# A change to a kernel

A Trainium2 kernel in raw Bass. Each change is traced through the code before it is run; then its result is given, and at the end why.

## The inputs

From the reference program:

~~~python
D_MODEL = 1024
BATCH = 1
SEQ = 256
DEPTH = 1
HEAD_DIM = 64
N_HEADS = D_MODEL // HEAD_DIM
N_FOX_HEADS = N_HEADS // 2
N_SB_HEADS = N_HEADS - N_FOX_HEADS
FOX_WIDTH = N_FOX_HEADS * HEAD_DIM
SB_WIDTH = N_SB_HEADS * HEAD_DIM
MIX_WIDTH = FOX_WIDTH + SB_WIDTH
IN_COLS = 3 * FOX_WIDTH + N_FOX_HEADS + 3 * SB_WIDTH
D_FF = ((8 * D_MODEL // 3 + 127) // 128) * 128
CONV_WIDTH = 3
BLOCK_Q = 128
EPS = 1e-6
DEPTH_2 = 2
N_MIXERS = 2
N_HEADS_2 = 8
HEAD_DIM_2 = D_MODEL // N_HEADS_2
ATTN_WIDTH = N_HEADS_2 * HEAD_DIM_2
BLOCK = 256
TOPK_BLOCKS = 3
QUERY_CHUNK = 32
D_FF_2 = int(math.ceil((8 * D_MODEL / 3) / 256) * 256)
N_ATTN_LAYERS = (DEPTH_2 + 1) // 2
N_CONV_LAYERS = DEPTH_2 // 2
_drawn_inputs = setup_inputs
def setup_inputs(seed=0):
    out = dict(first_inputs(seed))
    for name, value in second_inputs(seed + 1).items():
        if name != "x":
            out[name + "_2"] = value
    return out
def setup_inputs(seed=0):
    import zlib
    import numpy as np
    out = dict(_drawn_inputs(seed))
    spreads = {}
    factors = {'conv_b': 4.444, 'norm_mix_2': 4.657, 'norm_ffn_2': 6.76, 'q_gain_2': 8.0, 'k_gain_2': 8.0}
    for name, (base, spread) in spreads.items():
        noise = np.random.default_rng([zlib.crc32(name.encode()), seed]).standard_normal(out[name].shape)
        drawn = base * np.exp(spread * noise) if base else spread * noise
        out[name] = __import__('jax').numpy.asarray(drawn.astype(out[name].dtype))
    for name, factor in factors.items():
        out[name] = (out[name] * factor).astype(out[name].dtype)
    return out
~~~

## The kernel

This version passes the check below. Parts that the changes do not touch are left out, as marked.

~~~python
from contextlib import ExitStack
import concourse.bass as bass
from concourse import mybir
F32 = mybir.dt.float32
F32R = mybir.dt.float32r
ACT = mybir.ActivationFunctionType
ALU = mybir.AluOpType
AX = mybir.AxisListType
P = 128
T = 256
D = 1024
KT = D // P
# ... lines 13 to 25 left out
ADA = 24
ADA_W = 2048
# ... lines 28 to 54 left out
PIECES = ((0, 0, 15), (0, 16, 31), (0, 32, 47), (1, 0, 15), (1, 16, 31), (1, 32, 39), (1, 40, 47))
def at(const, step, i):
    return const if i is None else i * step + const
def heads_at(plan, c, h):
    return [head for head, slot in enumerate(plan) if slot == (c, h)]
def cols(const, step, i, size):
    return slice(const, const + size) if i is None else bass.ds(i * step + const, size)
def model_kernel(nc, x, attn_norm_g, w_in, forget_bias, fox_out_g, sb_out_g, w_out, ffn_norm_g, w_up,
# ... lines 63 to 65 left out
    with ctx:
# ... lines 67 to 77 left out
        ada_acc = sb("ada_acc", [P, 3, ADA_W])
# ... lines 79 to 87 left out
        ones = sb("ones", [P, P])
# ... lines 89 to 96 left out
        before = sb("before", [P, 2, P])
# ... lines 98 to 165 left out
        x_tok = ada_acc[:, 0, :].rearrange("p (t n) -> p t n", n=D)
        gate_row, gate_diag = ada_acc[:, 1, 0:D], ada_acc[:, 1, D:2 * D].rearrange("p (k n) -> p k n", n=P)
        o_sb = ada_acc[:, 2, :].rearrange("p (t n) -> p t n", n=D)
        bank = [ctx.enter_context(nc.psum_tensor(f"bank{n}", [P, 512], F32)) for n in range(8)]
# ... lines 170 to 178 left out
        ada_red = sem("ada_red")
        mod_done = sem("mod_done")
# ... lines 181 to 239 left out
        qk_a = sem("qk_a")
# ... lines 241 to 289 left out
        def rows(a, k=None):
            a = a if k is None else a[:, k, :]
# ... lines 292 to 301 left out
        def _(sp):
# ... lines 303 to 332 left out
            for n, (_, col) in enumerate(order1):
# ... lines 334 to 341 left out
            for n, (_, col) in enumerate(order2):
# ... lines 343 to 347 left out
            for n, (_, col) in enumerate(order3):
# ... lines 349 to 359 left out
        def _(pool):
            pool.memset(ident[:], 0.0).then_inc(consts, 1)
            pool.memset(ones[:], 1.0).then_inc(consts, 1)
# ... lines 363 to 381 left out
            for l in range(2):
                for s in range(3):
# ... lines 384 to 386 left out
                    if l:
                        pool.wait_ge(ada_red, s + 1)
                        pool.memset(ada_acc[:, s, :], 0.0).then_inc(ada_zero, 1)
                    first = ADA * l + 8 * s
                    if first == 0:
                        for n in range(3):
                            pool.memset(ada_acc[:, n, :], 0.0).then_inc(ada_zero, 1)
# ... lines 394 to 398 left out
                        for n, (pad, value) in enumerate(((q_pad, 1.0), (k_fox, 0.0), (k_pad, 0.0))):
                            for half in range(2):
                                if n or half:
                                    pool.wait_ge(pad_set, 2 * n + half)
                                pool.memset(pad[64 * (1 - half):64 * (2 - half), half:8:2, :], value).then_inc(pad_set, 1)
                    with pool.Fori(int(first == 0), 4) as i:
                        for j in range(2):
                            pool.wait_ge(ada_used, at(first + j - 1, 2, i))
                            fetch(j, i)
        @block.scalar
        def _(act):
# ... lines 410 to 424 left out
            def norm(n, m=None, shift=None, late=None):
                if late is not None:
# ... lines 427 to 436 left out
                if m is None:
                    return
                for j in range(4):
                    act.wait_ge(hx_ready, 8 * m + 2 * j + 2)
                    if shift is None:
# ... lines 442 to 474 left out
            def down_layer(c0):
# ... lines 476 to 482 left out
                if c0 == DOWN1:
                    act.wait_ge(final_sq_r, 1)
                    for k in range(KT):
                        act.activation(both_gain[:, k, :], ones[:], ACT.Identity, bias=eps[:], scale=final_sq[:, k:k + 1]
# ... lines 487 to 636 left out
            def head_rms(n):
                a, y = (h_a[:], h_y[:]) if n % 2 == 0 else (q_rms[:, 0, :], q_rms[:, 1, :])
                act.wait_ge(qk_a, n + 1)
# ... lines 640 to 642 left out
            def attend2(c, half):
                for h in heads_at(VALUES2, c, half):
                    act.wait_ge(pv2_done, h + 1)
                    act.activation(ot_hi[:, h, :], bank[5 + h % 2][:, 0:T], ACT.Copy).then_inc(o2_hi, 1)
                for h in heads_at(PROBS2, c, half):
# ... lines 648 to 651 left out
                for h in heads_at(SCORES2, c, half):
# ... lines 653 to 692 left out
        def _(dve):
# ... lines 694 to 706 left out
            def ada(n, i=None):
                s, k = n % ADA // 8, n % 8
                if n % 8 == 0 or i is not None:
# ... lines 710 to 713 left out
                dve.scalar_tensor_tensor(ada_acc[:, s, :], ada_raw[:, n % 2, :], silu_c[:, cols(k, ada_step[0], i, 1)],
                                         ada_acc[:, s, :], ALU.mult, ALU.add).then_inc(ada_used, 1)
            ada_step = [4]
            def norm(n, gain, shift=None, late=None):
                if late is not None:
# ... lines 719 to 731 left out
                def rest(j):
                    dve.wait_ge(h_hi, 8 * hn[0] + 2 * j + 2)
                    pair = slice(2 * j, 2 * j + 2)
                    if shift is None:
# ... lines 736 to 771 left out
            def update(src, j, gate):
                pair = slice(2 * j, 2 * j + 2)
                if gate is None:
# ... lines 775 to 783 left out
            def gated_pair(c, pair, p, i, convolve):
                gate, val = bank[2 * (p % 2)], bank[2 * (p % 2) + 1]
                if convolve:
                    for half, (src, done) in enumerate(((gate, gate_conv), (val, val_conv))):
                        dve.wait_ge(cv_lin, at(4 * pair + 2 * half + 2, 8, i))
                        for tap in (1, 0):
                            lag = 2 - tap
                            for q in (2 * half, 2 * half + 1):
                                tile, base = V_TAP[tap]
                                f = half * FT + 2 * p + q % 2
# ... lines 794 to 806 left out
                if pair or i is not None:
# ... lines 808 to 813 left out
            def gated_layer(c0, pair0, straight, convolve, ada0=None):
                def step(c, pair, p, i, j=None):
                    split(c + 2, i)
                    split(c + 3, i)
                    if ada0 is not None and i is not None:
# ... lines 819 to 866 left out
            def modulation(piece):
                l, first, last = PIECES[piece]
                dve.wait_ge(ada_red, piece + 1)
                link(dve.tensor_tensor(mod[:, l, first:last + 1], bank[7][:, first:last + 1],
                                       vec[:, 3, 6 * KT * l + first:6 * KT * l + last + 1], ALU.add))
                dve.sem_inc(mod_done, 1)
                for n, (sc, g) in enumerate(((SC_M, V_MIX2), (SC_F, V_FFN2))):
                    if first <= sc <= last:
                        link(dve.scalar_tensor_tensor(gain2[:, 2 * l + n, :], mod[:, l, sc:sc + KT], 1.0,
                                                      vec[:, 0, g + KT * l:g + KT * (l + 1)], ALU.add, ALU.mult))
# ... lines 877 to 889 left out
            for n in range(4):
                first = KT if n == 0 else 0
                dve.wait_ge(v_turned, n + 1)
                dve.tensor_copy(vec[:, n, first:ROWS[n]], bank[V_BANKS[n]][:, first:ROWS[n]]).then_inc(vec_ready, 1)
# ... lines 894 to 902 left out
            def place(c):
# ... lines 904 to 912 left out
                else:
# ... lines 914 to 916 left out
                    for half in range(2):
                        rows = slice(64 * half, 64 * half + 64)
                        ins = dve.tensor_scalar(pad[rows, 4 * g + half:4 * g + 4:2, :], src[rows], scale, None, ALU.mult)
# ... lines 920 to 958 left out
                                            bank[6 + t][:].rearrange("p (h d) -> p h d", d=64),
                                            rinv[:, 0:8, t:t + 1].broadcast_to([P, 8, 64]), ALU.mult)
                ins.then_inc(o_fox, 1)
            def attend(c, h):
                for n in heads_at(PROBS1, c, h):
                    if n >= 8:
                        stick_sum(n - 8)
                for n in heads_at(SCORES1, c, h):
                    fox_shift(n) if n < 8 else stick_parts(n - 8)
                for n in heads_at(PROBS1, c, h):
                    if n >= 8:
                        stick_mask(n - 8)
            def output_mean(g):
                dve.wait_ge(oss_ready, g + 1)
                dve.tensor_scalar(small[:, g, 2:4], small[:, g, 0:2], -0.5 / 512, -0.5 * EPS, ALU.mult,
                                  ALU.add).then_inc(oms_ready, 1)
            def output_norm(g):
                dve.wait_ge(oy, g + 1)
                a, y, t4, r4 = small[:, g, 2:4], small[:, g, 6:8], small[:, 2 + g, 0:2], small[:, 2 + g, 2:4]
                link(dve.tensor_tensor(t4, y, y, ALU.mult))
                link(dve.tensor_tensor(t4, t4, a, ALU.mult))
                link(dve.scalar_tensor_tensor(r4, t4, 1.5, y, ALU.add, ALU.mult))
                for t in range(2):
                    o = o_tok[:, t, g * 512:(g + 1) * 512]
                    dve.tensor_scalar(o, o if g == 0 else bank[6 + t][:], r4[:, t:t + 1], None, ALU.mult).then_inc(on_ready, 1)
            def output_lo(g):
                for j in (2 * g, 2 * g + 1):
                    dve.wait_ge(ot1_hi, j + 1)
                    for k in (2 * j, 2 * j + 1):
                        hi, lo = (fox_hi, fox_lo) if g == 0 else (act_hi, act_lo)
                        ins = dve.scalar_tensor_tensor(lo[:, k, :], bank[2 + j][:, (k % 2) * T:(k % 2 + 1) * T],
                                                       vcol(0, V_FOX + k), hi[:, k, :].bitcast(F32), ALU.mult, ALU.subtract)
                    ins.then_inc(ot1_lo, 1)
            EARLY = ((1, 1), (4, 1), (7, 1), (10, 1), (11, 1))
            for c in range(14):
                for h in range(2):
                    if (c, h) == (0, 1):
                        dve.wait_ge(f_rows_done, 1)
                        dve.tensor_scalar(f_z, bank[2][0:8, 0:T], fbias[:], None, ALU.add).then_inc(f_z_ready, 1)
                    if (c, h) == (1, 0):
                        dve.wait_ge(f_act, 1)
                        link(dve.tensor_scalar(f_neg[:], bank[2][:, 0:16].rearrange("p (t n) -> p t n", n=8), -1.0, 0.0,
                                               ALU.mult, ALU.max))
                        dve.wait_ge(f_act, 3)
                        dve.tensor_tensor(nlf[:], f_neg[:], f_log[:], ALU.add).then_inc(nlf_ready, 1)
                    if (c, h) == (1, 1):
                        dve.wait_ge(cum_done, 1)
                        dve.tensor_copy(f_rows, bank[3][0:4, :]).then_inc(f_rows_ready, 1)
                        dve.tensor_scalar(f_cum[:], bank[2][:, 16:32].rearrange("p (t n) -> p t n", n=8), -1.0, None,
                                          ALU.mult).then_inc(cum_ready, 1)
                    if (c, h) in EARLY:
                        place(c)
                    if c < LAST:
                        split_unit(c + 2, h)
                    if (c, h) == (8, 1):
                        fox_outputs()
                    attend(c, h)
                    if c >= LAST:
                        split_unit(c + 2, h)
                    if h == 1 and c < 12 and (c, h) not in EARLY:
                        place(c)
                    if (c, h) == (9, 1):
                        output_mean(0)
                        output_norm(0)
                    if (c, h) == (10, 1):
                        output_lo(0)
                    if (c, h) in ADA_AT1:
                        ada(ADA_AT1.index((c, h)))
            output_mean(1)
            output_norm(1)
            output_lo(1)
            for n in range(len(ADA_AT1), 16):
                ada(n)
            add_up(OUT1)
            norm(1, lambda k: vcol(0, V_FFN + k), late=(UP1 + 1, 0))
            split_unit(UP1 + 1, 1)
            modulation(0)
            link(dve.tensor_tensor(both2[:], gain2[:, 0, :], vec[:, 0, V_FINAL:V_FINAL + KT], ALU.mult))
            gated_layer(UP1, 0, 1, True)
            down_layer(DOWN1, 16, None)
# ... lines 1039 to 1045 stand in the diff
                a, src = (h_a[:], bank[7][:]) if n % 2 == 0 else (q_rms[:, 0, :], bank[7][:, 0:4])
                dve.tensor_scalar(a, src, -0.5 / P, -0.5 * EPS, ALU.mult, ALU.add).then_inc(qk_a, 1)
            def head_norm(n):
                dve.wait_ge(qk_y, n + 1)
                a, y, t = (h_a[:], h_y[:], h_t[:]) if n % 2 == 0 else (q_rms[:, 0, :], q_rms[:, 1, :], q_rms[:, 2, :])
                link(dve.tensor_tensor(t, y, y, ALU.mult))
                link(dve.tensor_tensor(t, t, a, ALU.mult))
                if n % 2:
                    link(dve.scalar_tensor_tensor(q_rstd[:, n // 2, :], t, 1.5, y, ALU.add, ALU.mult))
                    dve.sem_inc(qk_norm, 1)
                else:
                    link(dve.scalar_tensor_tensor(t, t, 1.5, y, ALU.add, ALU.mult))
                    dst = k2[:, 2 * (n // 2):2 * (n // 2) + 2, :]
                    dve.scalar_tensor_tensor(dst, dst, qk_gain[:], t.rearrange("p (t n) -> p t n", n=T),
                                             ALU.mult, ALU.mult).then_inc(qk_norm, 1)
            def attend2(c, half):
                for h in heads_at(VALUES2, c, half):
                    dve.wait_ge(o2_hi, h + 1)
                    dve.tensor_tensor(ot_lo[:, h, :], bank[5 + h % 2][:, 0:T], ot_hi[:, h, :].bitcast(F32),
                                      ALU.subtract).then_inc(o2_lo, 1)
                for s in heads_at(SCORES2, c, half):
                    dve.wait_ge(s2_done, s + 1)
                    b = bank[2 + s % 2]
                    rq = [q_rstd[:, s // 2, 2 * (s % 2) + t:2 * (s % 2) + t + 1] for t in range(2)]
                    dve.scalar_tensor_tensor(logit2[:, s % 2, 0:P], b[:, 0:P], rq[0], causal[:, P:T], ALU.mult, ALU.add)
                    link(dve.scalar_tensor_tensor(logit2[:, s % 2, P:3 * P], b[:, P:3 * P], rq[1], causal[:],
                                                  ALU.mult, ALU.add))
                    dve.tensor_reduce(nmax[:, s, 0:1], logit2[:, s % 2, 0:P], AX.X, ALU.max, negate=True)
                    dve.tensor_reduce(nmax[:, s, 1:2], logit2[:, s % 2, P:3 * P], AX.X, ALU.max,
                                      negate=True).then_inc(m2_ready, 1)
            def weights2(s):
                dve.wait_ge(e2_ready, s + 1)
                link(dve.reciprocal(rinv[:, s, :], rowsum[:, s, :]))
                for t, (lo, hi) in enumerate(((0, P), (P, 3 * P))):
                    ins = dve.tensor_scalar(prob2[:, s % 2, lo:hi], prob2[:, s % 2, lo:hi], rinv[:, s, t:t + 1], None,
                                            ALU.mult)
                ins.then_inc(p2_ready, 1)
            for c in range(14):
                for h in range(2):
                    if h == 1 and c - 1 in QK_AT:
                        head_norm(QK_AT.index(c - 1))
                    split_unit(QKV + c + 2, h)
                    if h == 0 and c - 1 in QK_AT:
                        head_mean(QK_AT.index(c - 1))
                    if h == 1 and c in V_AT:
                        n = V_AT.index(c)
                        dve.wait_ge(unit_done, 2 * (QKV + c) + 2)
                        dve.tensor_copy(v2[:, :, CW * n:CW * (n + 1)], bank[c % 2][:].rearrange("p (t n) -> p t n", n=T)
                                        ).then_inc(v2_ready, 1)
                    attend2(c, h)
                    if 2 <= c < 6:
                        final_residual(2 * (c - 2) + h)
                    if (c, h) in ADA_AT2:
# ... lines 1099 to 1104 stand in the diff
            modulation(3)
            gated_layer(UP2, PAIRS, 3, False, ADA + 8)
            down_layer(DOWN2, ADA + 16, lambda k: mod[:, 0, G_F + k:G_F + k + 1])
            norm(4, lambda k: gain2[:, 2, k:k + 1], shift=lambda k: mod[:, 1, SH_M + k:SH_M + k + 1], late=(IN3 + 1, 0))
            split_unit(IN3 + 1, 1)
            modulation(4)
            for c in range(12):
                split(IN3 + c + 2)
                g = c // 3
                src = bank[c % 2][:].rearrange("p (t n) -> p t n", n=T)
                dve.wait_ge(unit_done, 2 * (IN3 + c) + 2)
                if c % 3 == 0:
                    link(dve.tensor_copy(cgate, src))
                    dve.sem_inc(proj_free, 1)
                elif c % 3 == 1:
                    dve.tensor_tensor(cu, src, cgate, ALU.mult).then_inc(cu_ready, 1)
                    dve.wait_ge(cu_ready, g + 1)
                    dve.sem_inc(proj_free, 1)
                    for tap in (1, 0):
                        lag = 2 - tap
                        for t in range(2):
                            if tap == 1:
                                dve.wait_ge(sc_lin, 2 * g + t + 1)
                            else:
                                dve.wait_ge(sc_tap, 4 * g + t + 1)
                            dve.scalar_tensor_tensor(short[:, t, lag:T], cu[:, t, 0:T - lag],
                                                     vcol(0, V_CONV2 + KT * tap + 2 * g + t), short[:, t, lag:T],
                                                     ALU.mult, ALU.add).then_inc(sc_tap, 1)
                else:
                    dve.wait_ge(sc_tap, 4 * g + 4)
                    dve.tensor_tensor(bprod, src, short, ALU.mult).then_inc(sc_out, 1)
                    dve.wait_ge(sc_out, g + 1)
                    dve.sem_inc(proj_free, 1)
                    dve.wait_ge(sc_hi, g + 1)
                    pair = slice(2 * g, 2 * g + 2)
                    dve.tensor_tensor(ot_lo[:, pair, :], bprod, ot_hi[:, pair, :].bitcast(F32),
                                      ALU.subtract).then_inc(sc_lo, 1)
            split(OUT3 + 2)
            split(OUT3 + 3)
            add_up(OUT3, lambda k: mod[:, 1, G_M + k:G_M + k + 1])
            modulation(5)
            norm(5, lambda k: gain2[:, 3, k:k + 1], shift=lambda k: mod[:, 1, SH_F + k:SH_F + k + 1], late=(UP3 + 1, 0))
            split_unit(UP3 + 1, 1)
            modulation(6)
            gated_layer(UP3, 2 * PAIRS, 1, False)
            down_layer(DOWN3, None, None)
        @block.tensor
        def _(pe):
            def products(dst, a_hi, a_lo, b_hi, b_lo, start, stop):
                pe.matmul(dst, a_hi, b_hi, start=start, stop=False, skip_group_check=True)
                pe.matmul(dst, a_hi, b_lo, start=False, stop=False, skip_group_check=True)
                return pe.matmul(dst, a_lo, b_hi, start=False, stop=stop, skip_group_check=True)
            def half_chunk(c, h, dst, src_hi, src_lo, i=None, operand=None, moving=False):
                u = 2 * c + h
                pe.wait_ge(lo_ready, at(u + 1, 8, i))
                whi, wlo = unit(w_hi, u), unit(w_lo, u)
                if operand is not None:
                    arriving(u, h, dst, src_hi, src_lo, operand)
                    return
                for k in range(4 * h, 4 * h + 4):
                    for t in range(2):
                        o = dst[:, t * T:(t + 1) * T]
                        first, last = k == 0 and t == 0, k == KT - 1
                        if moving:
                            w = slice((k % 4) * CW, (k % 4 + 1) * CW)
                            tok = slice(t * P, (t + 1) * P)
                            ins = products(o, src_hi[:, k, tok], src_lo[:, k, tok], whi[:, w], wlo[:, w], first, last)
                        else:
                            w = slice((k % 4) * CW + t * P, (k % 4) * CW + (t + 1) * P)
                            ins = products(o, whi[:, w], wlo[:, w], src_hi[:, k, :], src_lo[:, k, :], first, last)
                ins.then_inc(unit_done, 1)
            def arriving(u, h, dst, src_hi, src_lo, operand):
                for j in (2 * h, 2 * h + 1):
                    tiles = [(k, t, slice((k % 4) * CW + t * P, (k % 4) * CW + (t + 1) * P)) for k in (2 * j, 2 * j + 1)
                             for t in range(2)]
                    pe.wait_ge(h_hi, 8 * operand + 2 * j + 2)
                    for k, t, w in tiles:
                        o = dst[:, t * T:(t + 1) * T]
                        pe.matmul(o, unit(w_hi, u)[:, w], src_hi[:, k, :], start=k == 0 and t == 0, stop=False,
                                  skip_group_check=True)
# ... lines 1185 to 1193 left out
            def output_chunk(c0, n, h, k_hi, k_lo, ready=None):
# ... lines 1195 to 1199 left out
                for outputs in (range(4),) if n < 3 else (range(2), range(2, 4)):
                    for r in tiles:
                        k = 4 * (n // 2) + 2 * h + r
                        if ready is not None and outputs[0] == 0:
# ... lines 1204 to 1215 left out
            def square_sums(n):
                if n == 2:
                    pe.wait_ge(both_ready, KT)
                for j in range(4):
                    pe.wait_ge(sq_ready, 4 * n + j + 1)
                    for k in (2 * j, 2 * j + 1):
                        w = both_gain[:, k, :] if n == 2 else ones[:]
                        ins = pe.matmul(bank[SUM_BANK[n]][:, 0:T], w, scr[:, k, :], start=k == 0, stop=k == KT - 1)
                ins.then_inc(ss_ready, 1)
            def final_sums():
                for j in range(4):
                    for k in (2 * j, 2 * j + 1):
                        ins = pe.matmul(bank[FINAL_BANK][:, 0:T], ones[:], scr[:, k, :], start=k == 0, stop=k == KT - 1)
                    ins.then_inc(final_ss, 1)
            def gated_layer(c0, pair0, straight, norm_no):
                def step(c, pair, p, i, operand=None):
                    if pair > 1 or i is not None:
                        pe.wait_ge(prod_ready, at(pair - 1, 2, i))
                    chunk(c, bank[2 * (p % 2)], act_hi, act_lo, i, operand)
                    chunk(c + 1, bank[2 * (p % 2) + 1], act_hi, act_lo, i)
                for p in range(straight):
                    step(c0 + 2 * p, pair0 + p, p, None, norm_no if p == 0 else None)
                with pe.Fori(0, (PAIRS - straight) // 2) as i:
                    for j in range(2):
                        p = straight + j
                        step(c0 + 2 * p, pair0 + p, p, i)
            def down_layer(c0, pair0):
                def rows(d, i=None):
                    pe.wait_ge(hid_lo_r, at(pair0 + d + 1, 4, i))
                    for h in range(2):
                        u = 2 * (c0 + d) + h
                        pe.wait_ge(lo_ready, at(u + 1, 8, i))
                        kt = 2 * d + h
                        for o in range(KT):
                            w = slice(o * P, (o + 1) * P)
                            ins = products(bank[4 + o // 2][:, (o % 2) * T:(o % 2 + 1) * T], unit(w_hi, u)[:, w],
                                           unit(w_lo, u)[:, w], hid_hi[:, cols(kt, 8, i, 1), :], hid_lo[:, cols(kt, 8, i, 1), :],
                                           kt == 0 and o % 2 == 0, False)
                        ins.then_inc(unit_done, 1)
                rows(0)
                rows(1)
                with pe.Fori(0, 2) as i:
                    for j in range(4):
                        rows(2 + j, i)
                pe.wait_ge(hid_lo_r, pair0 + 11)
                pe.wait_ge(lo_ready, 2 * (c0 + 11))
                for j in range(4):
                    for h in range(2):
                        u, kt = 2 * (c0 + 10) + h, 20 + h
                        for o in (2 * j, 2 * j + 1):
                            w = slice(o * P, (o + 1) * P)
                            ins = products(bank[4 + j][:, (o % 2) * T:(o % 2 + 1) * T], unit(w_hi, u)[:, w],
                                           unit(w_lo, u)[:, w], hid_hi[:, kt, :], hid_lo[:, kt, :], False, h == 1)
                        if j == 3:
                            ins.then_inc(unit_done, 1)
                    if j < 3:
                        ins.then_inc(bank_done, 1)
            def down_tokens(c0, pair0):
                def half_products(kt, u, j, first, last):
                    t, g = j // 2, slice(j % 2 * 512, (j % 2 + 1) * 512)
                    tok = slice(t * P, (t + 1) * P)
                    return products(bank[4 + j][:, :], hid_hi[:, kt, tok], hid_lo[:, kt, tok], unit(w_hi, u)[:, g],
                                    unit(w_lo, u)[:, g], first, last)
                def rows(d):
                    pe.wait_ge(hid_lo_r, pair0 + d + 1)
                    for h in range(2):
                        u = 2 * (c0 + d) + h
                        pe.wait_ge(lo_ready, u + 1)
                        for j in range(4):
                            ins = half_products(2 * d + h, u, j, (d, h) == (0, 0), False)
                        ins.then_inc(unit_done, 1)
                rows(0)
                residual_turn(0)
                rows(1)
                residual_turn(1)
                rows(2)
                gate_rows()
                for d in range(3, 10):
                    rows(d)
                pe.wait_ge(hid_lo_r, pair0 + 11)
                pe.wait_ge(lo_ready, 2 * (c0 + 11))
                for j in range(4):
                    for h in range(2):
                        ins = half_products(20 + h, 2 * (c0 + 10) + h, j, False, h == 1)
                        if j == 3:
                            ins.then_inc(unit_done, 1)
                    if j < 3:
                        ins.then_inc(bank_done, 1)
            def residual_turn(t):
                pe.wait_ge(prod_ready, 3 * PAIRS - 1 + t)
                for g in range(2):
                    for n in range(4):
                        ins = pe.transpose(bank[2 * (1 - t) + g][:, n * P:(n + 1) * P],
                                           res[:, 4 * g + n, t * P:(t + 1) * P], ident[:])
                    ins.then_inc(x_tok_turned, 1)
            def gate_rows():
                pe.wait_ge(diag_ready, KT)
                pe.wait_ge(x_tok_ready, 2)
# ... lines 1314 to 1328 stand in the diff
                for n in range(4):
                    k, t = 2 * j + n // 2, n % 2
                    ins = pe.transpose(bank[X_BANKS[j]][:, n * P:(n + 1) * P], x_in[:, t, k * P:(k + 1) * P], ident[:])
                ins.then_inc(x_turned, 1)
            pe.wait_ge(g_landed, 16)
            pe.transpose(bank[4][:, 0:KT], v_in[0:KT, 0, :], ident[0:KT, 0:KT]).then_inc(g_turned, 1)
            square_sums(0)
            pe.wait_ge(v_landed, 16 * len(vectors))
            pe.wait_ge(g_ready, 1)
            for n in range(4):
                pe.transpose(bank[V_BANKS[n]][:, 0:ROWS[n]], v_in[0:ROWS[n], n, :], ident[0:ROWS[n], 0:ROWS[n]]
                             ).then_inc(v_turned, 1)
            def forget_rows():
                pe.wait_ge(wf_ready, 2)
                for k in range(KT):
                    pe.wait_ge(h_lo, k // 2 + 1)
                    ins = products(bank[2][0:8, 0:T], wf_hi[:, k, :], wf_lo[:, k, :], act_hi[:, k, :], act_lo[:, k, :],
                                   k == 0, k == KT - 1)
                ins.then_inc(f_rows_done, 1)
            def forget_logits():
                pe.wait_ge(f_z_ready, 1)
                for t in range(2):
                    ins = pe.transpose(bank[2][:, 8 * t:8 * t + 8], f_z[:, t * P:(t + 1) * P], ident[0:8, 0:8])
                ins.then_inc(f_done, 1)
            def forget_sums():
                pe.wait_ge(nlf_ready, 1)
                pe.wait_ge(consts, 14)
                for n in range(2):
                    o = n * T
                    pe.matmul(bank[3][0:4, o:o + T], nlf[:, 0, n:8:2], upto[:], start=True, stop=False,
                              skip_group_check=True)
                    pe.matmul(bank[3][0:4, o + P:o + T], nlf[:, 1, n:8:2], upto[:, 0:P], start=False, stop=True,
                              skip_group_check=True)
                pe.matmul(bank[2][:, 16:24], upto[:, 0:P], nlf[:, 0, :], start=True, stop=True, skip_group_check=True)
                pe.matmul(bank[2][:, 24:32], ones[:], nlf[:, 0, :], start=False, stop=False, skip_group_check=True)
                pe.matmul(bank[2][:, 24:32], upto[:, 0:P], nlf[:, 1, :], start=False, stop=True,
                          skip_group_check=True).then_inc(cum_done, 1)
            def fox_scores(h):
                s = bank[2 + h % 2]
                if h >= 2:
                    pe.wait_ge(shift_ready, h - 1)
                k = k_fox[:, h, :]
                pe.matmul(s[:, 0:P], q_pad[:, h, 0:P], k[:, 0:P], start=True, stop=True)
                pe.matmul(s[:, P:3 * P], q_pad[:, h, P:T], k, start=True, stop=True).then_inc(score_done, 1)
            def fox_turn(h):
                pe.wait_ge(p_ready, h + 1)
                if h >= 2:
                    pe.wait_ge(pt_ready, h - 1)
                for n in range(3):
                    ins = pe.transpose(bank[4 + h % 2][:, n * P:(n + 1) * P], prob[:, h % 2, n * P:(n + 1) * P], ident[:])
                ins.then_inc(turn_done, 1)
            def stick_scores(h):
                z = bank[2 + h % 2]
                if h < 2:
                    pe.wait_ge(shift_ready, 7 + h)
                else:
                    pe.wait_ge(t_ready, h - 1)
                if h >= 4:
                    pe.wait_ge(ot1_lo, min(h - 3, 2))
                q = q_sb[:, h // 2, :]
                pe.matmul(z[:, 0:T], k_pad[:, h, 0:P], q, start=True, stop=True)
                pe.matmul(z[:, T:3 * P], k_pad[:, h, P:T], q[:, P:T], start=True, stop=True).then_inc(score_done, 1)
            def stick_sums(h):
                a = bank[4 + h % 2]
                m = sb_t[:, h % 2, :]
                pe.wait_ge(t_ready, h + 1)
                if h < 2:
                    pe.wait_ge(pt_ready, 7 + h)
                else:
                    pe.wait_ge(w_ready, h - 1)
                pe.matmul(a[:, 0:T], later[:], m[:, 0:T], start=True, stop=False, skip_group_check=True)
                pe.matmul(a[:, P:T], minus[:], m[:, T:3 * P], start=False, stop=True, skip_group_check=True)
                pe.matmul(a[:, T:3 * P], later[:], m[:, T:3 * P], start=False, stop=True,
                          skip_group_check=True).then_inc(turn_done, 1)
            def weighted_values(h):
                pe.wait_ge(pt_ready, h + 1)
                if h == 8:
                    pe.wait_ge(o_fox, 1)
                d = slice(64 * (h % 8), 64 * (h % 8) + 64)
                v = [v_tok[:, n, 64 * h:64 * h + 64] for n in range(2)]
                p = prob_t[:, h % 2, :] if h < 8 else sb_b[:, h % 2, :]
                pe.matmul(bank[6][:, d], p[:, 0:P], v[0], start=True, stop=True)
                pe.matmul(bank[7][:, d], p[:, P:T], v[0], start=True, stop=False)
                pe.matmul(bank[7][:, d], p[:, T:3 * P], v[1], start=False, stop=True).then_inc(pv_done, 1)
            def attend(c, half):
                for h in heads_at(VALUES1, c, half):
                    if h % 4 == 0:
                        pe.wait_ge(proj_free, 3 * (h // 4) + 3)
                    if PROBS1[h] != (c, half):
                        weighted_values(h)
                for h in heads_at(SCORES1, c, half):
                    if h == 0:
                        pe.wait_ge(cum_ready, 1)
                    if h % 4 == 0:
                        pe.wait_ge(proj_free, 3 * (h // 4) + 2)
                    if h in (0, 4):
                        pe.wait_ge(f_moved[h // 4], 64)
                    fox_scores(h) if h < 8 else stick_scores(h - 8)
                for h in heads_at(PROBS1, c, half):
                    fox_turn(h) if h < 8 else stick_sums(h - 8)
                    if VALUES1[h] == (c, half):
                        weighted_values(h)
            def output_turn(g):
                for j in (2 * g, 2 * g + 1):
                    if g == 0:
                        pe.wait_ge(t_ready, 3 + j)
                    else:
                        pe.wait_ge(w_ready, 5 + j)
                    for n in range(4):
                        k, t = 2 * j + n // 2, n % 2
                        pe.wait_ge(on_ready, 2 * g + t + 1)
                        ins = pe.transpose(bank[2 + j][:, n * P:(n + 1) * P], o_tok[:, t, k * P:(k + 1) * P], ident[:])
                    ins.then_inc(ot_turned, 1)
            def out1_chunk(n, h):
                if (n, h) == (0, 0):
                    pe.wait_ge(proj_free, 12)
                if (n, h) == (1, 0):
                    pe.wait_ge(t_ready, 8)
                output_chunk(OUT1, n, h, lambda k: (fox_hi if k < 4 else act_hi)[:, k, :],
                             lambda k: (fox_lo if k < 4 else act_lo)[:, k, :],
                             lambda k: pe.wait_ge(ot1_lo, k // 2 + 1))
            for c in range(14):
                if 2 <= c < 12:
                    pe.wait_ge(proj_free, c - 1)
                for h in range(2):
                    if c < 12:
                        half_chunk(c, h, bank[c % 2], act_hi, act_lo, operand=0 if c == 0 else None,
                                   moving=order1[c][0][1] == "v")
                    else:
                        out1_chunk(c - 12, h)
                    if (c, h) == (0, 0):
                        forget_rows()
                    if (c, h) == (0, 1):
                        forget_logits()
                    if (c, h) == (1, 0):
                        forget_sums()
                    attend(c, h)
                    if (c, h) == (10, 0):
                        output_turn(0)
            output_turn(1)
            for n in (2, 3):
                for h in range(2):
                    out1_chunk(n, h)
            square_sums(1)
            mod_sums(0)
            gated_layer(UP1, 0, 1, 1)
            down_layer(DOWN1, 0)
# ... lines 1476 to 1488 stand in the diff
                    for m in range(4):
                        ins = pe.matmul(bank[7][:, m:m + 1], h_sq[:, m * P:(m + 1) * P], ones[:, 0:1], start=True, stop=True)
                ins.then_inc(qk_ss, 1)
            def attend2(c, half):
                for s in heads_at(SCORES2, c, half):
                    b = bank[2 + s % 2]
                    pe.wait_ge(qk_norm, 2 * (s // 2) + 2)
                    if s >= 2:
# ... lines 1497 to 1502 stand in the diff
                        pe.wait_ge(pt2_ready, h)
                    for n in range(3):
                        ins = pe.transpose(bank[4][:, n * P:(n + 1) * P], prob2[:, h % 2, n * P:(n + 1) * P], ident[:])
                    ins.then_inc(t2_done, 1)
                for h in heads_at(VALUES2, c, half):
                    pe.wait_ge(pt2_ready, h + 1)
                    if h >= 2:
                        pe.wait_ge(o2_lo, h - 1)
                    if h % 2 == 0:
                        pe.wait_ge(v2_ready, h // 2 + 1)
                    o = bank[5 + h % 2]
                    v = [v2[:, n, P * h:P * h + P] for n in range(2)]
                    pt = prob2_t[:, h % 2, :]
                    pe.matmul(o[:, 0:T], v[0], pt[:, 0:T], start=True, stop=False, skip_group_check=True)
                    pe.matmul(o[:, P:T], v[1], pt[:, T:3 * P], start=False, stop=True,
# ... lines 1518 to 1523 stand in the diff
                output_chunk(OUT2, n, h, lambda k: ot_hi[:, k, :], lambda k: ot_lo[:, k, :],
                             lambda k: pe.wait_ge(o2_lo, k + 1))
            for c in range(16):
                if 2 <= c < 12:
                    if c - 2 in QK_AT:
                        pe.wait_ge(qk_sq, QK_AT.index(c - 2) + 1)
                    else:
                        pe.wait_ge(v2_ready, V_AT.index(c - 2) + 1)
                for h in range(2):
                    if c < 12:
                        half_chunk(QKV + c, h, bank[c % 2], act_hi, act_lo, operand=2 if c == 0 else None,
                                   moving=c in V_AT)
                    else:
                        out2_chunk(c - 12, h)
                    if h == 0 and c - 1 in QK_AT:
                        head_sums(QK_AT.index(c - 1))
                    attend2(c, h)
            square_sums(3)
            mod_sums(3)
            gated_layer(UP2, PAIRS, 3, 3)
            down_layer(DOWN2, PAIRS)
            square_sums(4)
            mod_sums(4)
            for c in range(12):
                if c >= 2:
                    pe.wait_ge(proj_free, 12 + c - 1)
                chunk(IN3 + c, bank[c % 2], act_hi, act_lo, operand=4 if c == 0 else None)
            for n in range(4):
                for h in range(2):
                    output_chunk(OUT3, n, h, lambda k: ot_hi[:, k, :], lambda k: ot_lo[:, k, :],
                                 lambda k: pe.wait_ge(sc_lo, k // 2 + 1) if k % 2 == 0 else None)
# ... lines 1555 to 1560 stand in the diff
          "conv_b", "w_down", "final_norm_g", "c_2", "w_ada_2", "b_ada_2", "norm_mix_2", "norm_ffn_2", "w_qkv_2",
          "w_o_2", "q_gain_2", "k_gain_2", "w_in_2", "conv_w_2", "w_out_2", "w_gate_up_2", "w_down_2"]
def kernel(**inputs):
    import numpy as np
    import concourse.bacc as bacc
    from concourse.bass_utils import run_bass_kernel_spmd
    nc = bacc.Bacc("TRN2", target_bir_lowering=False, num_devices=1)
    arrays, args = {}, []
    for name in INPUTS:
        a = np.ascontiguousarray(inputs[name])
        arrays[f"in_{name}"] = a
        args.append(nc.dram_tensor(f"in_{name}", a.shape, mybir.dt.from_np(a.dtype), kind="ExternalInput").ap())
    args.append(nc.dram_tensor("out", (1, T, D), F32, kind="ExternalOutput").ap())
    model_kernel(nc, *args)
    return run_bass_kernel_spmd(nc, [arrays], core_ids=[0]).results[0]["out"]
~~~

## The check

Each version is built for the chip and then run in the instruction-level simulator with its race detector on. The run must end, and the outputs must be finite and agree with the reference within bounds. A version can fail by a data race, a semaphore race, a deadlock, NaN or inf, wrong values, a read of memory that it has not written, or a refusal by the build. The simulator fills memory that was never written with NaN and refuses most reads of bytes that still belong to an earlier tile.

## Change 1, to the kernel above

~~~diff
--- before.py
+++ after.py
@@ -1039,7 +1039,6 @@
             norm(2, lambda k: both2[:, k:k + 1], shift=lambda k: mod[:, 0, SH_M + k:SH_M + k + 1], late=(QKV + 1, 0))
             split_unit(QKV + 1, 1)
             modulation(1)
-            modulation(2)
             final_scale()
             def head_mean(n):
                 dve.wait_ge(qk_ss, n + 1)
@@ -1099,6 +1098,7 @@
                         ada(ADA + ADA_AT2.index((c, h)))
                     for s in heads_at(SCORES2, c, h):
                         weights2(s)
+            modulation(2)
             add_up(OUT2, lambda k: mod[:, 0, G_M + k:G_M + k + 1])
             norm(3, lambda k: gain2[:, 1, k:k + 1], shift=lambda k: mod[:, 0, SH_F + k:SH_F + k + 1], late=(UP2 + 1, 0))
             split_unit(UP2 + 1, 1)
@@ -1314,15 +1314,20 @@
                 for g in range(2):
                     pe.matmul(bank[2 + g][:, :], ones[:], gate_diag[:, 4 * g:4 * g + 4, :], start=True, stop=True
                               ).then_inc(gate_spread, 1)
-            def mod_sums(piece):
+            def mod_sums(piece, begin=None, end=None):
                 l, first, last = PIECES[piece]
+                begin, end = first if begin is None else begin, last if end is None else end
                 pe.wait_ge(ada_used, ADA * l + 8 * (last // 16 + 1))
                 if piece:
                     pe.wait_ge(mod_done, piece)
-                for m in range(first, last + 1):
-                    ins = pe.matmul(bank[7][:, m:m + 1], ada_acc[:, m // 16, m % 16 * P:(m % 16 + 1) * P], ones[:, 0:1],
+                for m in range(begin, end + 1):
+                    ins = pe.matmul(bank[7][:, m:m + P], ada_acc[:, m // 16, m % 16 * P:(m % 16 + 1) * P], ones[:],
                                     start=True, stop=True)
-                ins.then_inc(ada_red, 1)
+                if end == last:
+                    ins.then_inc(ada_red, 1)
+            def idle_turns(n, spare):
+                for _ in range(n):
+                    pe.matmul(bank[spare][:, 0:P], ones[:], ones[:], start=True, stop=True)
             pe.wait_ge(consts, 9)
             pe.wait_ge(x_landed, 32)
             for j in range(4):
@@ -1476,13 +1481,12 @@
             square_sums(2)
             final_sums()
             mod_sums(1)
-            mod_sums(2)
             def head_sums(n):
                 pe.wait_ge(qk_sq, n + 1)
                 if n:
                     pe.wait_ge(qk_a, n)
                 else:
-                    pe.wait_ge(mod_done, 3)
+                    pe.wait_ge(mod_done, 2)
                 if n % 2 == 0:
                     ins = pe.matmul(bank[7][:], ones[:], h_sq[:], start=True, stop=True)
                 else:
@@ -1497,6 +1501,11 @@
                         pe.wait_ge(m2_ready, s - 1)
                     pe.matmul(b[:, 0:P], q2[:, s, 0:P], k2[:, s, 0:P], start=True, stop=True)
                     pe.matmul(b[:, P:3 * P], q2[:, s, P:T], k2[:, s, :], start=True, stop=True).then_inc(s2_done, 1)
+                if (c, half) == (11, 0):
+                    pe.wait_ge(qk_a, 8)
+                    mod_sums(2, 32, 37)
+                if (c, half) == (11, 1):
+                    mod_sums(2, 38, 41)
                 for h in heads_at(PROBS2, c, half):
                     pe.wait_ge(p2_ready, h + 1)
                     if h:
@@ -1518,6 +1527,7 @@
                               skip_group_check=True).then_inc(pv2_done, 1)
             def out2_chunk(n, h):
                 if (n, h) == (0, 0):
+                    mod_sums(2, 42, 47)
                     pe.wait_ge(v2_ready, 4)
                 if (n, h) == (1, 0):
                     pe.wait_ge(m2_ready, 8)
@@ -1555,6 +1565,7 @@
             mod_sums(5)
             square_sums(5)
             mod_sums(6)
+            idle_turns(8, 5)
             gated_layer(UP3, 2 * PAIRS, 1, 5)
             down_tokens(DOWN3, 2 * PAIRS)
 INPUTS = ["x", "attn_norm_g", "w_in", "forget_bias", "fox_out_g", "sb_out_g", "w_out", "ffn_norm_g", "w_up", "conv_w",
~~~

### Trace

1. The diff, hunk by hunk.
- DVE: `modulation(2)` leaves its place before `final_scale()`.
- DVE: `modulation(2)` reappears after the 14-trip loop, before `add_up(OUT2, ...)`. It touches bank 7 columns 32..47, `mod`, `gain2`, `ada_red` and `mod_done`.
- PE: `mod_sums` gains `begin`/`end`. Its output becomes `bank[7][:, m:m + P]`, its moving operand `ones[:]`, and `ada_red` is raised only when `end == last`. `idle_turns` is new.
- PE: `mod_sums(2)` leaves, and `head_sums(0)` waits `mod_done` 2 instead of 3.
- PE: at (11, 0) there is a wait for `qk_a` 8 and then columns 32..37; at (11, 1), columns 38..41.
- PE: `out2_chunk(0, 0)` does columns 42..47.
- PE: `idle_turns(8, 5)` follows `mod_sums(6)`.

2. Does the wide matmul give the same numbers? The stationary operand is `ada_acc[:, m // 16, ...]`, 128 by 128; the moving operand is `ones[:]`, 128 by 128. The output is 128 by 128 with every column equal to the old single column. For piece 0, m = 0 writes columns 0..127, m = 1 writes 1..128, and m = 15 writes 15..142. Column m is last written by trip m, because later trips begin at m + 1. The Trainium skill's PSUM page says a `first_mm` matmul clears the bank's bits and overwrites, and that PSUM writes land in issue order. Values 0..15 are therefore right. In piece 2, m = 47 ends at column 174, inside the 512 of the bank. The operands are fp32 in SBUF and the output is fp32 in PSUM, which is legal.

3. Do the extra columns hit live data? The highest written column is 174, inside the first half of bank 7 (0..255). That half held the down layer's output 6. Its reader, the update of pair 3, precedes the last square that `square_sums` awaits with `sq_ready`. After DOWN1 and DOWN2, `square_sums(2)` and `square_sums(4)` run before `mod_sums(1)` and `mod_sums(4)`. A sum in `SUM_BANK[n][:, 0:T]` placed in bank 7 would already overlap columns 16..31, so widening creates no new kind of overlap there. Between pieces, `pe.wait_ge(mod_done, piece)` orders the DVE read of the previous columns before the next write. For example, piece 6 waits for 6, which the sixth increment, in `modulation(5)`, supplies. That closes the clobbering of columns 40..47 by piece 5 as well, since piece 6 rewrites them.

4. Can `head_sums(0)` start with `mod_done` at 2? Its matmul covers all of bank 7. Only pieces 0 and 1 were written before it, and `modulation(1)` reads columns 16..31 through `link` before `dve.sem_inc(mod_done, 1)`. Piece 2 is not in the bank yet. The lowered wait covers exactly the reads outstanding; with the old 3 it would have hung.

5. Is bank 7 quiet from (11, 0) until `modulation(2)`? Its users in this phase are `head_sums` and `head_mean`. `qk_a` is raised once per `head_mean`, so 8 means all eight reads are finished, the last of them from `bank[7][:, 0:4]`. The values of `QK_AT` and `V_AT` are left out. If 11 were in `QK_AT`, `head_sums(7)` would come at c = 12 and the wait would hang. The printed lines point the other way: `out2_chunk(0, 0)` guards banks 0 and 1 with `v2_ready` 4 alone, which fits chunk 11 being a V chunk. Then `head_sums(7)` is issued at c = 11, h = 0, at the latest, ahead of `attend2(11, 0)`.

6. Can that wait form a cycle with DVE? DVE reaches `head_mean(7)` at its c = 11, h = 0, at the latest, and so before its own `attend2(11, 0)`. It needs `qk_ss` 8, which PE has already issued. Its earlier work, `attend2(10, 1)` and `weights2`, depends on PE items issued at (10, 1) or before. The slot rule inside `split_unit` is left out; the new wait follows half 0 of chunk 11 on PE. No cycle appears in the printed lines.

7. Are the three parts of piece 2 whole? 32..37, 38..41 and 42..47 make sixteen columns with none missing. Part 1 spills through 37 + 127 = 164, and parts 2 and 3 rewrite their own columns afterwards. Part 2 does not touch columns below 38. Only the last part has `end == last` (47), so `ada_red` becomes 3 once, on its last matmul. MATMULs complete in program order, as the TensorE page of the Trainium skill states, so that single increment covers the parts. `output_chunk` for OUT2 appears to use banks 0..3, judging by its guards `v2_ready` and `m2_ready`; values use 5 and 6, and transposes 4.

8. Does the input survive so long? Piece 2 reads `ada_acc[:, 2, :]`. Pool zeroes slot 2 only after `pool.wait_ge(ada_red, s + 1)`, that is 3. Slots 0 and 1 need 1 and 2, raised by pieces 0 and 1 as before. DVE needs slot 2 in `down_layer(DOWN2, ADA + 16, ...)`, long after. In Pool's order, slot 1's fetches precede the wait for 3, so the s = 0 and s = 1 accumulations are not held. The part waits `ada_used` 24, met by DOWN1.

9. Is piece 2's result needed earlier than the new `modulation(2)`? By its columns it feeds SC_F and G_F. `gain2[:, 1, ...]` is first read in `norm(3)` and `G_F` of layer 0 in DOWN2; both follow. `final_residual` is left out, but its name and place give no use of them. `mod_sums(3)` waits for `mod_done` 3, and `modulation(2)` needs only `ada_red` 3 from c = 12, so the order runs forward.

10. Does `idle_turns(8, 5)` destroy something? It writes bank 5, columns 0..127, from initialised `ones`. DOWN2's contents were read before `square_sums(4)` finished, the IN3 chunks use banks 0 and 1, and what OUT3 writes is read in `add_up(OUT3, ...)`, before `modulation(5)` raises `mod_done` to 6, for which `mod_sums(6)` waits. The next writer is `down_tokens`, on PE, with a fresh start. The one open point is `SUM_BANK[5]`, which is left out: were it 5, the sum could be overwritten before `norm(5)` reads it, since `mod_done` 6 precedes that read. Nothing printed puts it at 5, and the argument is named `spare`.

11. Weighing. The arithmetic, semaphore counts and bank 7 ordering close on printed lines. The riskiest new access is piece 2's write into bank 7 at (11, 0), closed by `pe.wait_ge(qk_a, 8)`. The residue is the unseen `SUM_BANK[5]` and `QK_AT`. The forecast is that the version passes.

Verdict before the run: it passes the check (chance of passing: 84 in 100).

### Result

The version passed the check. It also gave the right result on a Trainium2 chip.

## Why change 1 passed

A near version deadlocked:

~~~text
DeadlockException: Deadlock detected!
simulate(): machine quiescent with 52 timeline(s) still parked — deadlock:
  core 0 I-1372: parked on SemWait { wait: SyncWait { sync_type: semaphore, id: 175, ant_name: Some("qk_a"), wait_mode: sem_ge_imm, wait_value: Some(1), wait_reg: None }, receive_overhead_ns: 8 }
  core 0 I-217: parked on SemWait { wait: SyncWait { sync_type: semaphore, id: 105, ant_name: Some("lo_ready"), wait_mode: sem_ge_imm, wait_value: Some(106), wait_reg: None }, receive_overhead_ns: 0 }
[cut]
~~~

From that version to this one:

~~~diff
--- before.py
+++ after.py
@@ -1487,5 +1487,5 @@
                     pe.wait_ge(qk_a, n)
                 else:
-                    pe.wait_ge(mod_done, 3)
+                    pe.wait_ge(mod_done, 2)
                 if n % 2 == 0:
                     ins = pe.matmul(bank[7][:], ones[:], h_sq[:], start=True, stop=True)
~~~

The change is easiest to break at the first use of bank 7 in the QKV phase. `head_sums(0)` gates on `mod_done`, and the change moves the third increment of that semaphore, in `modulation(2)`, behind the 14-trip DVE loop. The line that keeps it right is `pe.wait_ge(mod_done, 2)`: by then only `modulation(0)` and `modulation(1)` have bank 7 reads to finish, and both precede the loop.

With 3 the code makes a cycle. PE waits in `head_sums(0)`. DVE's `head_mean(0)`, inside the loop, waits for `qk_ss` 1, which that same function raises. `modulation(2)` follows the loop and needs `ada_red` 3, which PE raises only in `mod_sums(2, 42, 47)`, reached at c = 12.

The message fits: a timeline is parked on `qk_a` at 1, as in `act.wait_ge(qk_a, n + 1)` for n = 0, which needs `head_mean(0)`. PE's own wait is likely in the cut part. The two versions differ only in the 3 and the 2.

The later return to bank 7 is covered by `pe.wait_ge(qk_a, 8)`, issued before the first part of piece 2; no shown run removes it. The rule that decides is the code's own semaphore order.

The trace in hindsight. Step 4 decided it: it counted two increments before the loop and said of the old wait, "with the old 3 it would have hung", which the near run confirms. Step 9 supplies the other half of the cycle, `ada_red` 3 from c = 12. 

Step 5 inferred the left-out `QK_AT`; the pass settles that `head_sums(7)` is issued before the wait for `qk_a` 8, though not at which chunk. Steps 6 and 8 leaned on left-out lines of `split_unit` and of Pool's fetches; no deadlock followed. Step 10's doubt about the left-out `SUM_BANK[5]` did no harm in the run, but its value stays unseen.

To carry over. When a step that raises a semaphore is moved behind a loop, recount every wait on that semaphore, on any engine, that the loop's own progress depends on, and lower it to the increments raised before the loop, after checking that the lower count covers every read outstanding in the shared bank.
